# Residual update after the mixer fused over both token halves, with the x_prod, x_new and h_high counts renumbered to match

A Trainium2 kernel in raw Bass, reviewed for correctness before it was run.

## The reference

~~~python
import jax, jax.numpy as jnp
from jax import lax
import numpy as np
D_MODEL = 1024
BATCH = 1
SEQ = 512
DEPTH = 2
DEC_BATCH = 1
DEC_SEQ = 32
PAST_LEN = 512
CHUNK = 64
Q_BLOCK = 128
D_FF = 2816
N_SUB = 3
MLA_HEADS = 8
MLA_NOPE = 64
MLA_ROPE = 32
MLA_V = 64
Q_RANK = 256
KV_RANK = 128
MLA_IN = Q_RANK + KV_RANK + MLA_ROPE
RET_HEADS = 8
RET_DK = 64
RET_DV = 64
RET_IN = 2 * RET_HEADS * RET_DK + 2 * RET_HEADS * RET_DV
D_IN = MLA_IN + RET_IN
D_MIX = MLA_HEADS * MLA_V + RET_HEADS * RET_DV
ROPE_BASE = 10000.0
EPS = 1e-6
MLA_SCALE = (MLA_NOPE + MLA_ROPE) ** -0.5
RET_SCALE = RET_DK ** -0.5
NEG_INF = -1e30
kernel_name = "hybrid_mla_retention_streaming_step"
def rms_norm(x, g=None):
    xf = x.astype(jnp.float32)
    y = xf * lax.rsqrt(jnp.mean(jnp.square(xf), axis=-1, keepdims=True) + EPS)
    if g is not None:
        y = y * g.astype(jnp.float32)
    return y.astype(x.dtype)
def rope(x, pos):
    half = x.shape[-1] // 2
    inv = ROPE_BASE ** (-jnp.arange(half, dtype=jnp.float32) / half)
    ang = pos.astype(jnp.float32)[:, None] * inv[None, :]
    cos = jnp.cos(ang)[:, None, :]
    sin = jnp.sin(ang)[:, None, :]
    xf = x.astype(jnp.float32)
    x1, x2 = xf[..., :half], xf[..., half:]
    return jnp.concatenate([x1 * cos - x2 * sin, x2 * cos + x1 * sin], axis=-1).astype(x.dtype)
def swiglu(h, w1, w3, w2):
    return (jax.nn.silu(h @ w1) * (h @ w3)) @ w2
def modulated_pre(x, g, mods, j):
    return rms_norm(x, g) * (1.0 + mods[:, 3 * j + 1, None]) + mods[:, 3 * j, None]
def gated_post(x, o, g, mods, j, coef):
    return x + coef * mods[:, 3 * j + 2, None] * rms_norm(o, g)
def mla_project(z, pos, q_norm_g, kv_norm_g, w_uq, w_uk):
    b, s, _ = z.shape
    q_lat = rms_norm(z[..., :Q_RANK], q_norm_g)
    kv_lat = rms_norm(z[..., Q_RANK:Q_RANK + KV_RANK], kv_norm_g)
    k_pe = rope(z[..., Q_RANK + KV_RANK:MLA_IN][:, :, None, :], pos)[:, :, 0, :]
    q = (q_lat @ w_uq).reshape(b, s, MLA_HEADS, MLA_NOPE + MLA_ROPE)
    q_pe = rope(q[..., MLA_NOPE:], pos)
    q_abs = jnp.einsum('bshn,rhn->bshr', q[..., :MLA_NOPE],
                       w_uk.reshape(KV_RANK, MLA_HEADS, MLA_NOPE))
    return q_abs, q_pe, kv_lat, k_pe
def mla_attend(q_abs, q_pe, kv_lat, k_pe, q_pos, k_pos):
    s = jnp.einsum('bqhr,bkr->bhqk', q_abs, kv_lat) + jnp.einsum('bqhd,bkd->bhqk', q_pe, k_pe)
    s = s.astype(jnp.float32) * MLA_SCALE
    allowed = (k_pos[None, :] // CHUNK) <= (q_pos[:, None] // CHUNK)
    p = jax.nn.softmax(jnp.where(allowed, s, NEG_INF), axis=-1).astype(kv_lat.dtype)
    return jnp.einsum('bhqk,bkr->bqhr', p, kv_lat)
def mla_output(o_lat, w_uv):
    b, s = o_lat.shape[:2]
    o = jnp.einsum('bshr,rhv->bshv', o_lat, w_uv.reshape(KV_RANK, MLA_HEADS, MLA_V))
    return o.reshape(b, s, MLA_HEADS * MLA_V)
def ret_project(z, pos):
    b, s, _ = z.shape
    hk, hv = RET_HEADS * RET_DK, RET_HEADS * RET_DV
    q = rope(z[..., :hk].reshape(b, s, RET_HEADS, RET_DK), pos)
    k = rope(z[..., hk:2 * hk].reshape(b, s, RET_HEADS, RET_DK), pos) * RET_SCALE
    v = z[..., 2 * hk:2 * hk + hv].reshape(b, s, RET_HEADS, RET_DV)
    g = z[..., 2 * hk + hv:]
    return q, k, v, g
def retention_block(state, q, k, v):
    t = q.shape[1]
    log_g = jnp.log1p(-jnp.exp2(-5.0 - jnp.arange(RET_HEADS, dtype=jnp.float32)))
    n = jnp.arange(t, dtype=jnp.float32)
    diff = n[:, None] - n[None, :]
    decay = jnp.where(diff >= 0.0, jnp.exp(jnp.maximum(diff, 0.0)[None] * log_g[:, None, None]), 0.0)
    qf, kf, vf = q.astype(jnp.float32), k.astype(jnp.float32), v.astype(jnp.float32)
    scores = jnp.einsum('bnhd,bmhd->bhnm', qf, kf) * decay[None]
    o = jnp.einsum('bhnm,bmhv->bnhv', scores, vf)
    cross = jnp.exp((n + 1.0)[:, None] * log_g[None, :])
    o = o + jnp.einsum('bnhd,bhdv->bnhv', qf, state) * cross[None, :, :, None]
    k_dec = kf * jnp.exp((t - 1.0 - n)[:, None] * log_g[None, :])[None, :, :, None]
    new_state = jnp.exp(t * log_g)[None, :, None, None] * state + jnp.einsum('bmhd,bmhv->bhdv', k_dec, vf)
    return new_state, o
def ret_output(o, g):
    b, s = o.shape[:2]
    return rms_norm(o).reshape(b, s, RET_HEADS * RET_DV).astype(g.dtype) * jax.nn.silu(g)
def setup_inputs(seed: int = 0) -> dict:
    key = jax.random.key(seed)
    ks = jax.random.split(key, 24)
    f32 = jnp.float32
    nrm = lambda k, shape, scale: jax.random.normal(k, shape, f32) * scale
    return {
        'x_prompt': nrm(ks[0], (BATCH, SEQ, D_MODEL), 1.0),
        'x_sample': nrm(ks[1], (DEC_BATCH, DEC_SEQ, D_MODEL), 1.0),
        'cache_kv_latent': nrm(ks[2], (DEPTH, DEC_BATCH, PAST_LEN, KV_RANK), 1.0),
        'cache_k_rope': nrm(ks[3], (DEPTH, DEC_BATCH, PAST_LEN, MLA_ROPE), 1.0),
        'state_ret': nrm(ks[4], (DEPTH, DEC_BATCH, RET_HEADS, RET_DK, RET_DV), 0.5),
        'c_prompt': nrm(ks[5], (BATCH, D_MODEL), 1.0),
        'c_sample': nrm(ks[6], (DEC_BATCH, D_MODEL), 1.0),
        'ada_w': nrm(ks[7], (DEPTH, D_MODEL, 3 * N_SUB * D_MODEL), 0.3 * D_MODEL ** -0.5),
        'ada_b': nrm(ks[8], (DEPTH, 3 * N_SUB * D_MODEL), 0.02),
        'norm_pre': 1.0 + nrm(ks[9], (DEPTH, N_SUB, D_MODEL), 0.05),
        'norm_post': 1.0 + nrm(ks[10], (DEPTH, N_SUB, D_MODEL), 0.05),
        'ffn_w1': nrm(ks[11], (DEPTH, 2, D_MODEL, D_FF), D_MODEL ** -0.5),
        'ffn_w3': nrm(ks[12], (DEPTH, 2, D_MODEL, D_FF), D_MODEL ** -0.5),
        'ffn_w2': nrm(ks[13], (DEPTH, 2, D_FF, D_MODEL), D_FF ** -0.5),
        'w_in': nrm(ks[14], (DEPTH, D_MODEL, D_IN), D_MODEL ** -0.5),
        'q_norm': 1.0 + nrm(ks[15], (DEPTH, Q_RANK), 0.05),
        'kv_norm': 1.0 + nrm(ks[16], (DEPTH, KV_RANK), 0.05),
        'w_uq': nrm(ks[17], (DEPTH, Q_RANK, MLA_HEADS * (MLA_NOPE + MLA_ROPE)), Q_RANK ** -0.5),
        'w_uk': nrm(ks[18], (DEPTH, KV_RANK, MLA_HEADS * MLA_NOPE), KV_RANK ** -0.5),
        'w_uv': nrm(ks[19], (DEPTH, KV_RANK, MLA_HEADS * MLA_V), KV_RANK ** -0.5),
        'w_out': nrm(ks[20], (DEPTH, D_MIX, D_MODEL), D_MIX ** -0.5),
    }
def reference(x_prompt, x_sample, cache_kv_latent, cache_k_rope, state_ret, c_prompt, c_sample,
              ada_w, ada_b, norm_pre, norm_post, ffn_w1, ffn_w3, ffn_w2,
              w_in, q_norm, kv_norm, w_uq, w_uk, w_uv, w_out):
    def mixer_prompt(h, l):
        b, s, _ = h.shape
        pos = jnp.arange(s, dtype=jnp.int32)
        z = h @ w_in[l]
        q_abs, q_pe, kv_lat, k_pe = mla_project(z[..., :MLA_IN], pos, q_norm[l], kv_norm[l], w_uq[l], w_uk[l])
        nb = s // Q_BLOCK
        qa = q_abs.reshape(b, nb, Q_BLOCK, MLA_HEADS, KV_RANK).swapaxes(0, 1)
        qp = q_pe.reshape(b, nb, Q_BLOCK, MLA_HEADS, MLA_ROPE).swapaxes(0, 1)
        qpos = pos.reshape(nb, Q_BLOCK)
        o_lat = lax.map(lambda a: mla_attend(a[0], a[1], kv_lat, k_pe, a[2], pos), (qa, qp, qpos))
        o_lat = o_lat.swapaxes(0, 1).reshape(b, s, MLA_HEADS, KV_RANK)
        o_mla = mla_output(o_lat, w_uv[l])
        q, k, v, g = ret_project(z[..., MLA_IN:], pos)
        nc = s // CHUNK
        to_blocks = lambda t: t.reshape(b, nc, CHUNK, *t.shape[2:]).swapaxes(0, 1)
        r0 = jnp.zeros((b, RET_HEADS, RET_DK, RET_DV), jnp.float32)
        r_fin, o_ret = lax.scan(lambda r, xs: retention_block(r, xs[0], xs[1], xs[2]), r0,
                                (to_blocks(q), to_blocks(k), to_blocks(v)))
        o_ret = ret_output(o_ret.swapaxes(0, 1).reshape(b, s, RET_HEADS, RET_DV), g)
        out = jnp.concatenate([o_mla, o_ret], axis=-1) @ w_out[l]
        return out, (kv_lat, k_pe, r_fin.astype(h.dtype))
    def mixer_sample(h, l):
        t = h.shape[1]
        pos = PAST_LEN + jnp.arange(t, dtype=jnp.int32)
        z = h @ w_in[l]
        q_abs, q_pe, kv_lat, k_pe = mla_project(z[..., :MLA_IN], pos, q_norm[l], kv_norm[l], w_uq[l], w_uk[l])
        kv_all = jnp.concatenate([cache_kv_latent[l].astype(kv_lat.dtype), kv_lat], axis=1)
        kpe_all = jnp.concatenate([cache_k_rope[l].astype(k_pe.dtype), k_pe], axis=1)
        k_pos = jnp.arange(PAST_LEN + t, dtype=jnp.int32)
        o_mla = mla_output(mla_attend(q_abs, q_pe, kv_all, kpe_all, pos, k_pos), w_uv[l])
        q, k, v, g = ret_project(z[..., MLA_IN:], pos)
        r_new, o_ret = retention_block(state_ret[l].astype(jnp.float32), q, k, v)
        o_ret = ret_output(o_ret, g)
        out = jnp.concatenate([o_mla, o_ret], axis=-1) @ w_out[l]
        return out, (kv_lat, k_pe, r_new.astype(h.dtype))
    def layer(x, c, l, mixer):
        mods = (jax.nn.silu(c) @ ada_w[l] + ada_b[l]).reshape(c.shape[0], 3 * N_SUB, D_MODEL)
        h = modulated_pre(x, norm_pre[l, 0], mods, 0)
        x = gated_post(x, swiglu(h, ffn_w1[l, 0], ffn_w3[l, 0], ffn_w2[l, 0]), norm_post[l, 0], mods, 0, 0.5)
        h = modulated_pre(x, norm_pre[l, 1], mods, 1)
        o, st = mixer(h, l)
        x = gated_post(x, o, norm_post[l, 1], mods, 1, 1.0)
        h = modulated_pre(x, norm_pre[l, 2], mods, 2)
        x = gated_post(x, swiglu(h, ffn_w1[l, 1], ffn_w3[l, 1], ffn_w2[l, 1]), norm_post[l, 2], mods, 2, 0.5)
        return x, st
    y_prompt, y_sample = x_prompt, x_sample
    lat_p, kpe_p, ret_p, lat_s, kpe_s, ret_s = [], [], [], [], [], []
    for l in range(DEPTH):
        y_prompt, (a, b_, r) = layer(y_prompt, c_prompt, l, mixer_prompt)
        lat_p.append(a); kpe_p.append(b_); ret_p.append(r)
        y_sample, (a, b_, r) = layer(y_sample, c_sample, l, mixer_sample)
        lat_s.append(a); kpe_s.append(b_); ret_s.append(r)
    new_kv_latent_prompt = jnp.stack(lat_p)
    new_k_rope_prompt = jnp.stack(kpe_p)
    new_state_ret_prompt = jnp.stack(ret_p)
    new_kv_latent_sample = jnp.stack(lat_s)
    new_k_rope_sample = jnp.stack(kpe_s)
    new_state_ret_sample = jnp.stack(ret_s)
    return (y_prompt, y_sample, new_kv_latent_prompt, new_k_rope_prompt, new_state_ret_prompt,
            new_kv_latent_sample, new_k_rope_sample, new_state_ret_sample)
_drawn_inputs = setup_inputs
def setup_inputs(seed=0):
    import zlib
    import numpy as np
    out = dict(_drawn_inputs(seed))
    spreads = {}
    factors = {'cache_k_rope': 3.931, 'norm_post': 3.379, 'q_norm': 8.0}
    for name, (base, spread) in spreads.items():
        noise = np.random.default_rng([zlib.crc32(name.encode()), seed]).standard_normal(out[name].shape)
        drawn = base * np.exp(spread * noise) if base else spread * noise
        out[name] = __import__('jax').numpy.asarray(drawn.astype(out[name].dtype))
    for name, factor in factors.items():
        out[name] = (out[name] * factor).astype(out[name].dtype)
    return out
~~~

## The kernel before

This version passed the check below.

Parts that the change does not touch are left out, as marked.

~~~python
from contextlib import ExitStack
import numpy as np
import concourse.bass as bass
from concourse import mybir
F32 = mybir.dt.float32
F32R = mybir.dt.float32r
BF16 = mybir.dt.bfloat16
ALU = mybir.AluOpType
ACT = mybir.ActivationFunctionType
AX = mybir.AxisListType
P = 128
D = 1024
DEPTH = 2
NP_, NS = 512, 32
T = NP_ + NS
HT = T // 2
TW = T + 4
HB = TW - HT
HP = T + 16
PAST = 512
D_FF = 2816
KD = D // P
FT = D_FF // P
HEADS = 8
NOPE, ROPE, VD = 64, 32, 64
Q_RANK, KV_RANK = 256, 128
RDK = 64
EPS = 1e-6
MLA_SCALE = float((NOPE + ROPE) ** -0.5)
RET_SCALE = float(RDK ** -0.5)
NEG = -1e30
DN_T = FT // 2
UP_C = 2 * FT
DN_C = 2 * KD
Z_EARLY = 5
Z_C = Z_EARLY + 16
UQ_C = 2
MIX_C = Z_C + UQ_C + 1 + KD
OUT_C0 = Z_C + UQ_C + 1
RING = (2, 0, 4, 6)
TOK_BANK = (2, 3, 0, 1, 4)
KN_BANK = (6, 7, 2, 3)
V_BANK = ((2, 0), (3, 1), (0, 6), (1, 7))
CH = UP_C + DN_C + MIX_C + UP_C + DN_C
FFN_C = (0, UP_C + DN_C + MIX_C)
MIX_C0 = UP_C + DN_C
assert CH % 2 == 0 and UP_C % 4 == 0 and DN_C % 4 == 0 and MIX_C % 4 == 0
MODS = 9 * KD
ADA_RING = 4
N_SHIFT = 6
LO_SHIFT = 6
FIRST_TILES = 2 * KD - N_SHIFT
SHIFT_COLS = 64
ADA_A = 48
ADA_B = 24
COL_A = 8
COL_B = 4
N_CONST = 8
TRI = 10 * P
ST_AT = [0, 512, 896, 1152]
TOK_AT = [0, P, HT - P]
TOK = len(TOK_AT)
SUM_AT = HT + NS
N_EARLY = 4
SQ = N_EARLY + KD - 1
SUMS = KD - N_EARLY + 3
ITEMS = [("p", 0), ("p", 1), ("s", 0), ("p", 2), ("s", 1), ("p", 3)]
UNITS = [(i, kind, n, j) for i, (kind, n) in enumerate(ITEMS) for j in ((3, 2, 1, 0) if kind == "p" else (0,))]
NU = len(UNITS)
RET_CAST = (2, 4, 6, 10)
FIRST_UNIT = [min(u for u in range(NU) if UNITS[u][0] == i) for i in range(len(ITEMS))]
LAST_UNIT = [max(u for u in range(NU) if UNITS[u][0] == i) for i in range(len(ITEMS))]
# ... lines 73 to 77 left out
def streaming_trunk(nc, a, o):
    ctx = ExitStack()
    with ctx:
        def sb(name, shape, dt=F32):
            return ctx.enter_context(nc.sbuf_tensor(name, shape, dt))
        def overlay(alternatives):
            made, size = {}, 0
            for group in alternatives:
                with ExitStack() as scope:
                    total = 0
                    for item in group:
                        if isinstance(item, list):
                            inner, more = overlay(item)
                            room = "room_" + next(iter(inner))
                            scope.enter_context(nc.sbuf_tensor(room, [P, more // 4], F32))
                            made.update(inner)
                            total += more
                        else:
                            name, shape, dt = item
                            made[name] = scope.enter_context(nc.sbuf_tensor(name, shape, dt))
# ... lines 98 to 100 left out
        def signal(name, per_layer, before=0):
            return Signal(ctx.enter_context(nc.semaphore(name)), per_layer, before)
# ... lines 103 to 186 left out
        ps = ctx.enter_context(nc.psum_tensor("ps", [P, 8, 512], F32))
        def pair(b):
            return ps[:, b:b + 2, 0:HT]
        def biases(b):
            return ps[:, b + 1, HT:HB]
        def halves(t):
            return t.rearrange("p (t n) -> p t n", t=2)
        def by_token(t):
            return ps[:, 5, SUM_AT + t * TOK:SUM_AT + (t + 1) * TOK]
        def c_psum(v):
            return ps[:, 4 + 2 * v:6 + 2 * v, :].rearrange("p b n -> p (b n)")
        landed = [signal(f"landed{i}", 16 * CH // 2) for i in range(2)]
        hi_done = signal("hi_done", CH)
        lo_done = signal("lo_done", CH, 2)
        w_used = signal("w_used", CH, 2)
        ada_landed = [signal(f"ada_landed{i}", 16 * MODS // ADA_RING) for i in range(ADA_RING)]
        ada_done = signal("ada_done", 2 * MODS, 2 * FIRST_TILES)
        columns = signal("columns", COL_A + COL_B, 10)
        c_placed = signal("c_placed", 2)
        x_prod = signal("x_prod", 48)
        x_new = signal("x_new", 48)
        x_sq = signal("x_sq", 24)
        sums = signal("sums", 3 * SUMS, 2)
        sq_added = signal("sq_added", 3 * SQ, 2)
        rooted = signal("rooted", 9)
        inverted = signal("inverted", 9)
        inv_spread = signal("inv_spread", 6)
        h_high = signal("h_high", 78)
        h_ready = signal("h_ready", 54)
        H_AT = (0, 26, 52)
        R_AT = (0, 18, 36)
        up_out = signal("up_out", 4 * FT, 4)
        up_silu = signal("up_silu", 4 * FT)
        up_mul = signal("up_mul", 4 * FT, 4)
        up_hi = signal("up_hi", 2 * FT)
        up_lo = signal("up_lo", 2 * FT, 2)
        half_mm = signal("half_mm", 3)
        half_sq = signal("half_sq", 3)
        half_ev = signal("half_ev", 3)
        out_ev = signal("out_ev", 24)
        out_sq = signal("out_sq", 24)
        z_mul = signal("z_mul", Z_C)
# ... lines 229 to 283 left out
        mla_high = signal("mla_high", 5)
        mla_low = signal("mla_low", 5)
        cache_new = signal("cache_new", 4)
        stored = signal("stored", 16 * 4)
        const_first = signal("const_first", 0)
        const_in = signal("const_in", 0)
        x_in = [signal(f"x_in{i}", 0) for i in range(4)]
        ident_in = signal("ident_in", 0)
        c_spread = signal("c_spread", 0)
        c_kept = signal("c_kept", 0)
        c_col_in = signal("c_col_in", 0)
        c_col_act = signal("c_col_act", 0)
        first_in = [signal(f"first_in{t}", 0) for t in range(FIRST_TILES)]
        shift_in = [signal(f"shift_in{i}", 0) for i in range(N_SHIFT)]
        shift_mm = signal("shift_mm", 0)
        filled = signal("filled", 0)
        y_out = signal("y_out", 0)
        def high_count(l, j, t, m):
            return H_AT[j] + (2 if l or j else 0) + (8 + 2 * m + 2 if t else m + 1)
        def ready_count(l, j, m):
            return R_AT[j] + 2 * m + 4 if l or j else 2 * max(m, LO_SHIFT - 1) + 4
        def x_count(j, t, m):
            return 2 * KD * j + KD * t + m + 1
        def first_tile(t):
            return KD + t if t < KD else N_SHIFT + t - KD
        block = ctx.enter_context(nc.Block())
        @block.sync
        def _(sp):
            def load_ada(tile, slot):
                sp.dma_start(ada_w[:, slot, :], a["ada"][bass.ds(tile, 1)].rearrange("a p n -> p (a n)"))\
                    .then_inc(ada_landed[slot].sem, 16)
            def load_chunk(l, c, slot, src, width):
                sp.wait_ge(lo_done.sem, lo_done.at(l, c - 1))
                sp.dma_start(raw[:, slot, 0:width], src.rearrange("a p n -> p (a n)"))\
                    .then_inc(landed[slot].sem, 16)
            def load_first_ada(t):
                sp.dma_start(ada_first[:, t, :], a["ada"][bass.ds(first_tile(t), 1)].rearrange("a p n -> p (a n)"))\
                    .then_inc(first_in[t].sem, 16)
            def load_shift(f):
                sp.dma_start(ada_first[:, FIRST_TILES + f, :], a["ada_first"][bass.ds(f, 1)].rearrange("a p n -> p (a n)"))\
                    .then_inc(shift_in[f].sem, 16)
# ... lines 325 to 424 left out
            for m in range(KD):
                sp.wait_ge(x_new.sem, x_new.at(DEPTH - 1, x_count(2, 1, m)))
                sp.dma_start(o["y"][:, m, :], x[:, m, :]).then_inc(y_out.sem, 16)
            sp.wait_ge(y_out.sem, 16 * KD)
            sp.wait_ge(stored.sem, stored.at(DEPTH, 0))
        @block.gpsimd
        def _(pool):
# ... lines 432 to 438 left out
            def add_square(l, j, m, buf):
                pool.wait_ge(out_sq.sem, out_sq.at(l, j * KD + m + 1))
                pool.wait_ge(sq_added.sem, sq_added.at(l, j * SQ + N_EARLY + m))
                pool.tensor_tensor(squares[:, :], squares[:, :], tmp_s[:, buf, :], ALU.add).then_inc(sq_added.sem, 1)
            def add_first_squares(l, j):
                pool.wait_ge(out_sq.sem, out_sq.at(l, j * KD + 2))
                pool.tensor_tensor(squares[:, :], tmp_s[:, 0, :], tmp_s[:, 1, :], ALU.add).then_inc(sq_added.sem, 2)
            def add_x_squares(l, j, m):
                pool.wait_ge(x_sq.sem, x_sq.at(l, j * KD + m + 1))
                if m == 1:
                    pool.tensor_tensor(squares[:, :], tmp_s[:, 0, :], tmp_s[:, 1, :], ALU.add).then_inc(sq_added.sem, 2)
                else:
                    pool.wait_ge(sq_added.sem, sq_added.at(l, j * SQ + m))
# ... lines 452 to 477 left out
            for l in range(DEPTH):
# ... lines 479 to 483 left out
                for n in range(4):
                    pool.wait_ge(ret_prod.sem, ret_prod.at(l, n + 2))
                    pool.tensor_tensor(ret_v[:, n, :], ret_v[:, n, :], ret_g[:, n, :], ALU.mult).then_inc(ret_gate.sem, 1)
                for n in range(4):
                    pool.wait_ge(ret_high.sem, ret_high.at(l, n + 1))
# ... lines 489 to 499 left out
        def _(pe):
# ... lines 501 to 517 left out
            def first_high(chunk):
                for t, w_t in enumerate((HT, HB)):
# ... lines 520 to 522 left out
                    for k in range(KD):
# ... lines 524 to 527 left out
                        for w in range(2):
                            if t == 0 and k == 0:
                                pe.wait_ge(lo_done.sem, lo_done.at(0, chunk + w + 1))
                            pe.matmul(ps[:, 2 * w + t, 0:w_t], w_hi[:, w, k * P:(k + 1) * P], h_hi[:, k, n],
# ... lines 532 to 534 left out
            def tile3(bank, slot, kk, hi, lo, start, stop, second=HT):
# ... lines 536 to 542 left out
                for t in range(2):
                    n = slice(t * HT, t * HT + width[t])
                    last = pe.matmul(ps[:, bank + t, 0:width[t]], wl, hi[:, n], start=False, stop=stop)
                return last
            def add_squares(src, bank, start, stop, mat):
                for t in range(2):
                    last = pe.matmul(ps[:, bank + t, 0:HT], mat[:, :], src[:, t * HT:(t + 1) * HT],
                                     start=start, stop=stop)
                return last
            def token_sums(src, t, start, stop):
                for b, at in enumerate(TOK_AT):
                    last = pe.matmul(by_token(t)[:, b:b + 1], src[:, t * HT + at:t * HT + at + P], ones[:, 0:1],
                                     start=start and b == 0, stop=stop, skip_group_check=True)
                return last
            def half_sums(l, j, t):
                if t == 0:
# ... lines 559 to 567 left out
                token_sums(tmp_s[:, 1, :], t, False, True).then_inc(sums.sem, 1)
            def spread(l, j, t):
                pe.wait_ge(inverted.sem, inverted.at(l, 3 * j + 2 + t))
                for b in range(2):
                    c = t * TOK + b
                    pe.transpose(ps[:, 4 + t, b * P:(b + 1) * P], tok_inv[:, c:c + 1].to_broadcast([P, P]), ident[:, :])
                c = t * TOK + 2
                pe.transpose(ps[:, 4 + t, HT - NS:HT], tok_inv[P - NS:P, c:c + 1].to_broadcast([NS, P]),
                             ident[P - NS:P, P - NS:P]).then_inc(inv_spread.sem, 1)
            def first_tiles(l, j, chunk):
                post = (l, j - 1) if j else (l - 1, 2)
                if (l, j) == (0, 0):
                    first_high(chunk)
                for w in range(2 if l or j else 0):
                    pe.wait_ge(lo_done.sem, lo_done.at(l, chunk + w + 1))
                    for k in range(KD):
                        if w == 0 and k == (0 if j == 2 else 1):
                            half_sums(*post, 1)
                        if w == 0 and k == 5:
                            spread(*post, 1)
                        if w == 0:
                            pe.wait_ge(h_high.sem, h_high.at(l, high_count(l, j, 0, k)))
                        pe.matmul(ps[:, 2 * w, 0:HT], w_hi[:, w, k * P:(k + 1) * P], h_hi[:, k, 0:HT],
                                  start=k == 0, stop=False)
                        pe.matmul(ps[:, 2 * w, 0:HT], w_lo[:, w, k * P:(k + 1) * P], h_hi[:, k, 0:HT],
                                  start=False, stop=False)
                for k in range(KD if l or j else 0):
                    pe.wait_ge(h_high.sem, h_high.at(l, high_count(l, j, 1, k)))
                    for w in range(2):
                        pe.matmul(ps[:, 2 * w + 1, 0:HB], w_hi[:, w, k * P:(k + 1) * P], h_hi[:, k, HT:HT + HB],
                                  start=k == 0, stop=False)
                        pe.matmul(ps[:, 2 * w + 1, 0:HB], w_lo[:, w, k * P:(k + 1) * P], h_hi[:, k, HT:HT + HB],
                                  start=False, stop=False)
                for w in range(2):
                    for k in range(KD):
                        if w == 0:
                            pe.wait_ge(h_ready.sem, h_ready.at(l, ready_count(l, j, k)))
                        for t, w_t in enumerate((HT, HB)):
                            n = slice(t * HT, t * HT + w_t)
                            last = pe.matmul(ps[:, 2 * w + t, 0:w_t], w_hi[:, w, k * P:(k + 1) * P], h_lo[:, k, n],
                                             start=False, stop=k == KD - 1)
                        if w == 0 and k % 2:
                            if k == KD - 1:
                                last.then_inc(w_used.sem, 1)
# ... lines 612 to 640 left out
            def out_tiles(l, j, chunk0, per_tile, chunk_tiles, operand, ready):
                def tile(m, mm, first):
                    if not first:
                        pe.wait_ge(out_ev.sem, out_ev.at(l, j * KD + m - 1))
                    k = 0
                    for q in range(per_tile):
# ... lines 647 to 663 left out
            def last_tile(l, j, chunk0, per_tile, chunk_tiles, operand):
                pe.wait_ge(out_ev.sem, out_ev.at(l, j * KD + KD - 2))
                n0 = chunk0 + (KD - 1) * per_tile
                last_k = per_tile * chunk_tiles - 1
# ... lines 668 to 697 left out
            def mixer(l):
# ... lines 699 to 953 left out
                def operand(k):
                    return (ret_hi[:, k, :], ret_lo[:, k, :]) if k < 4 else (mla_hi[:, k - 4, :], mla_lo[:, k - 4, :])
                out_tiles(l, 1, MIX_C0 + OUT_C0, 1, KD, operand, ready)
            pe.wait_ge(c_col_act.sem, 1)
# ... lines 958 to 967 left out
        def _(act):
# ... lines 969 to 979 left out
            def root_of(l, sig, n, bank, count):
                nc.scalar.activation(halves(root[:, :]), pair(bank), ACT.Sqrt, bias=eps[:, 0:1],
                                     scale=1.0 / count).then_inc(sig.sem, 1)
            def token_root(t):
                n = slice(t * TOK, (t + 1) * TOK)
                nc.scalar.activation(tok_root[:, n], by_token(t), ACT.Sqrt, bias=eps[:, 0:1], scale=1.0 / D)\
                    .then_inc(rooted.sem, 1)
            def scaled(l, j, t, m):
                if l or j:
                    act.wait_ge(x_new.sem, x_new.at(l, x_count(j - 1, t, m)))
                elif t == 0:
                    act.wait_ge(x_in[m // 2].sem, 16)
                for v, n in ((0, slice(HT, NP_)), (1, slice(NP_, T))) if t else ((0, slice(0, HT)),):
                    nc.scalar.activation(h_hi[:, m, n], x[:, m, n], ACT.Copy, scale=mul_pre[:, j, v, m:m + 1])\
                        .then_inc(h_high.sem, 1)
            def shift_columns(l, j):
                act.wait_ge(columns.sem, columns.at(l, COL_A if j else 0))
                for v in range(2):
                    c = 3 * j * KD
                    nc.scalar.copy(h_hi[:, :, T + 2 * v:T + 2 * v + 2],
                                   mods[:, v, c:c + KD].unsqueeze(2).to_broadcast([P, KD, 2])).then_inc(h_high.sem, 1)
            def last_tile(l, j, chunk0, per_tile, o_buf, pre):
                in_u = per_tile == 2
                ahead = 5 if in_u else 2
                if pre is not None:
                    pre_l, pre_j, chunk = pre
                act.wait_ge(half_mm.sem, half_mm.at(l, j + 1))
                act.wait_ge(sq_added.sem, sq_added.at(l, j * SQ + N_EARLY + KD - 2))
                nc.scalar.activation(tmp_s[:, 1, 0:HT], ps[:, 2, 0:HT], ACT.Square).then_inc(half_sq.sem, 1)
                act.wait_ge(columns.sem, columns.at(l, (2, COL_A, COL_A + 2)[j]))
                nc.scalar.activation(o_buf[:, KD - 1, 0:HT], ps[:, 2, 0:HT], ACT.Copy,
                                     scale=mul_post[:, j, 0, KD - 1:KD]).then_inc(half_ev.sem, 1)
                act.wait_ge(sums.sem, sums.at(l, (j + 1) * SUMS - 1))
                token_root(0)
                if pre is not None:
                    high(pre_l, chunk, 0, KD * P)
                    if in_u:
                        shift_columns(pre_l, pre_j)
                        for m in range(ahead):
                            scaled(pre_l, pre_j, 0, m)
                act.wait_ge(w_used.sem, w_used.at(l, chunk0 + KD * per_tile))
                nc.scalar.activation(tmp_s[:, 1, HT:T], ps[:, 3, 0:HT], ACT.Square).then_inc(out_sq.sem, 1)
                if pre is not None and in_u:
                    high(pre_l, chunk + 1, 1, KD * P)
                if pre is not None and not in_u:
                    shift_columns(pre_l, pre_j)
                    for m in range(ahead):
                        scaled(pre_l, pre_j, 0, m)
                act.wait_ge(sums.sem, sums.at(l, (j + 1) * SUMS))
                token_root(1)
                if pre is not None and not in_u:
                    high(pre_l, chunk + 1, 1, KD * P)
                n = NP_ - HT
                nc.scalar.activation(o_buf[:, KD - 1, HT:NP_], ps[:, 3, 0:n], ACT.Copy,
                                     scale=mul_post[:, j, 0, KD - 1:KD])
                nc.scalar.activation(o_buf[:, KD - 1, NP_:T], ps[:, 3, n:HT], ACT.Copy,
                                     scale=mul_post[:, j, 1, KD - 1:KD]).then_inc(out_ev.sem, 1)
                if pre is not None:
                    for m in range(ahead, KD):
                        scaled(pre_l, pre_j, 0, m)
                    pre_scale(pre_l, pre_j, chunk)
            def pre_scale(l, j, next_chunk):
                def squared(m):
                    if m < 2:
                        act.wait_ge(sums.sem, sums.at(l, j * SUMS))
                    elif m < N_EARLY + 2:
                        act.wait_ge(sq_added.sem, sq_added.at(l, j * SQ + max(2, m - 1)))
                    else:
                        act.wait_ge(sums.sem, sums.at(l, j * SUMS + m - N_EARLY - 1))
                    nc.scalar.activation(tmp_s[:, m % 2, :], x[:, m, :], ACT.Square).then_inc(x_sq.sem, 1)
                if l or j:
                    for m in range(KD):
                        scaled(l, j, 1, m)
                        if m >= 3:
                            squared(m - 3)
                    for m in range(KD - 3, KD):
                        squared(m)
                else:
                    high(l, next_chunk + 1, 1, KD * P)
                    act.wait_ge(columns.sem, 6)
                    for t in range(2):
                        for m in range(KD):
                            scaled(l, j, t, m)
                    shift_columns(l, j)
                    act.wait_ge(ada_done.sem, 2 * FIRST_TILES)
                    for v in range(2):
                        nc.scalar.copy(c_all[:, v, :], c_psum(v)).then_inc(c_kept.sem, 1)
                    for m in range(KD):
                        squared(m)
                high(l, next_chunk + 2, 0, KD * P)
                act.wait_ge(sums.sem, sums.at(l, (j + 1) * SUMS - 2))
                root_of(l, rooted, 2 * j, 6, D)
                high(l, next_chunk + 3, 1, KD * P)
            def up(l, s):
                base = FFN_C[s]
                def tile(i, f, last_width, ahead=True):
                    n = s * FT + i * 2 + f
                    for k in range(2) if ahead else ():
                        high_at(l, base, i * 2 + f + 1, k, last_width if f else KD * P)
                    act.wait_ge(up_out.sem, up_out.at(l, 2 * n + 1))
# ... lines 1080 to 1083 left out
                    nc.scalar.copy(u_hi[:, bass.ds(i * 2 + f, 1), :].rearrange("p a n -> p (a n)"),
                                   tmp_v[:, f, :]).then_inc(up_hi.sem, 1)
                tile(0, 0, KD * P, ahead=False)
                tile(0, 1, KD * P)
                with act.Fori(1, FT // 2 - 1) as i:
# ... lines 1089 to 1091 left out
                tile(FT // 2 - 1, 1, DN_T * P)
            def out_tiles(l, j, chunk0, per_tile, chunk_tiles, o_buf):
                nc.scalar.activation(eps_root[:, :], eps[:, :], ACT.Sqrt)
                def tile(m, mm, i2):
                    if i2 is not None and per_tile == 2:
                        for k in range(2):
                            high_at(l, chunk0, m + 1, k, chunk_tiles * P)
# ... lines 1099 to 1101 left out
                    act.wait_ge(sq_added.sem, sq_added.at(l, j * SQ + N_EARLY + m - 1))
                    nc.scalar.activation(halves(tmp_s[:, mm, :]), pair(2 * mm), ACT.Square).then_inc(out_sq.sem, 1)
                    act.wait_ge(columns.sem, columns.at(l, (2, COL_A, COL_A + 2)[j]))
                    for t in range(2):
                        n = NP_ - t * HT if t else HT
                        nc.scalar.activation(o_buf[:, m, t * HT:t * HT + n], ps[:, 2 * mm + t, 0:n], ACT.Copy,
                                             scale=mul_post[:, j, 0, m:m + 1])
                    nc.scalar.activation(o_buf[:, m, NP_:T], ps[:, 2 * mm + 1, NP_ - HT:HT], ACT.Copy,
                                         scale=mul_post[:, j, 1, m:m + 1]).then_inc(out_ev.sem, 1)
                for i in range(KD // 2 - 1):
                    for mm in range(2):
# ... lines 1113 to 1122 left out
            def mixer(l):
# ... lines 1124 to 1159 left out
                for n in range(8):
                    if n % 4 == 3:
                        used(l, MIX_C0 + Z_C + n // 4)
                    else:
                        act.wait_ge(uq_mm.sem, uq_mm.at(l, n - n // 4 + 1))
                    nc.scalar.copy(halves(uq_dst[n]), pair(RING[n % 4])).then_inc(uq_ev.sem, 1)
                for n in range(5):
                    act.wait_ge(tok_mm.sem, tok_mm.at(l, n + 1))
# ... lines 1168 to 1274 left out
        def _(dve):
            v_ = nc.vector
            GROUPS = (slice(0, NP_), slice(NP_, T))
# ... lines 1278 to 1285 left out
            def first_dots(t, done, v):
# ... lines 1287 to 1292 left out
                n = t % ADA_RING
                v_.tensor_tensor_reduce(junk[done % 2], ada_first[:, t, :], c_psum(v), 1.0, 0.0, ALU.mult, ALU.add,
                                        acc[:, v, n:n + 1]).then_inc(ada_done.sem, 1)
            def first_mods(t, count):
                dve.wait_ge(ada_done.sem, 2 * (t + count))
                n = first_tile(t)
                for v in range(2):
                    v_.tensor_tensor(mods[:, v, n:n + count], acc[:, v, 0:count], ada_b[:, n:n + count], ALU.add)\
                        .then_inc(columns.sem, 1)
            def ada_group(l, land_n, n0, done0, first_ffn=False):
                b0 = l * MODS + 16 + done0
                for t in range(ADA_RING):
# ... lines 1305 to 1308 left out
                    for v in range(2):
                        dve.wait_ge(ada_done.sem, ada_done.at(l, 2 * done0 + (2 * t + v - 1)))
                        v_.tensor_tensor_reduce(junk[v], ada_w[:, t, :], c_psum(v), 1.0,
                                                ada_b[:, b0 + t:b0 + t + 1], ALU.mult, ALU.add,
                                                mods[:, v, n0 + t:n0 + t + 1]).then_inc(ada_done.sem, 1)
            def pre_columns(l, j, layer_of):
                for v in range(2):
                    c = (3 * j + 1) * KD
                    v_.scalar_tensor_tensor(out=mul_pre[:, j, v, :], in0=mods[:, v, c:c + KD], scalar=1.0,
                                            in1=g_pre[:, bass.ds(layer_of * 3 * KD + j * KD, KD)],
                                            op0=ALU.add, op1=ALU.mult).then_inc(columns.sem, 1)
            def post_columns(l, j):
                for v in range(2):
                    c = (3 * j + 2) * KD
                    v_.scalar_tensor_tensor(out=mul_post[:, j, v, :], in0=mods[:, v, c:c + KD],
                                            scalar=1.0 if j == 1 else 0.5,
                                            in1=g_post[:, bass.ds(l * 3 * KD + j * KD, KD)],
                                            op0=ALU.mult, op1=ALU.mult).then_inc(columns.sem, 1)
            def turn_over(post, pre):
                if post is not None:
                    l, j, o_buf = post
                    def invert(t):
                        dve.wait_ge(rooted.sem, rooted.at(l, 3 * j + 2 + t))
                        n = slice(t * TOK, (t + 1) * TOK)
                        v_.reciprocal(tok_inv[:, n], tok_root[:, n]).then_inc(inverted.sem, 1)
                    for t in range(2):
                        n = slice(t * HT, (t + 1) * HT)
                        invert(t)
                        dve.wait_ge(inv_spread.sem, inv_spread.at(l, 2 * j + t + 1))
                        for m in range(KD):
                            if t == 0 and m == KD - 1:
                                dve.wait_ge(half_ev.sem, half_ev.at(l, j + 1))
                            else:
                                dve.wait_ge(out_ev.sem, out_ev.at(l, j * KD + m + 1))
                            c = x_count(j, t, m)
                            prod = ps[:, 6 + m % 2, 0:HT]
                            if t or m >= 2:
                                dve.wait_ge(x_new.sem, x_new.at(l, c - 2))
                            v_.tensor_tensor(prod, o_buf[:, m, n], ps[:, 4 + t, 0:HT], ALU.mult).then_inc(x_prod.sem, 1)
                            dve.wait_ge(x_prod.sem, x_prod.at(l, c))
                            v_.tensor_tensor(x[:, m, n], x[:, m, n], prod, ALU.add).then_inc(x_new.sem, 1)
                if pre is not None:
                    l, j = pre
                    first = not (l or j)
                    def low_shift():
                        dve.wait_ge(columns.sem, columns.at(l, COL_A if j else 0))
                        dve.wait_ge(h_high.sem, h_high.at(l, 3 * KD + 2 if first else H_AT[j] + 2))
                        for v in range(2):
                            c = 3 * j * KD
# ... lines 1358 to 1363 left out
                    for m in range(KD):
                        if first and m == 4:
                            dve.wait_ge(shift_mm.sem, 1)
                            for v in range(2):
                                v_.tensor_tensor(mods[:, v, 0:N_SHIFT], ps[:, 3, v:N_SHIFT * SHIFT_COLS:SHIFT_COLS],
                                                 ada_b[:, 0:N_SHIFT], ALU.add).then_inc(columns.sem, 1)
                        if first and m == LO_SHIFT:
                            low_shift()
                        if first and m % 2 == 0:
                            dve.wait_ge(x_in[m // 2].sem, 16)
                        dve.wait_ge(h_high.sem, h_high.at(l, high_count(l, j, 1, m)))
                        for v, n in enumerate(GROUPS):
                            v_.scalar_tensor_tensor(out=h_lo[:, m, n], in0=x[:, m, n], scalar=mul_pre[:, j, v, m:m + 1],
                                                    in1=h_hi[:, m, n].bitcast(F32), op0=ALU.mult, op1=ALU.subtract)\
                                .then_inc(h_ready.sem, 1)
                    dve.wait_ge(rooted.sem, rooted.at(l, 3 * j + 1))
                    v_.reciprocal(rinv[:, :], root[:, :]).then_inc(inverted.sem, 1)
            def ffn(l, s):
                with dve.Fori(0, FT // 2) as i:
                    for f in range(2):
# ... lines 1384 to 1386 left out
                        dve.wait_ge(w_used.sem, w_used.at(l, FFN_C[s] + i * 4 + 2 * f + 1))
                        v_.tensor_tensor(halves(tmp_s[:, f, :]), pair(4 * f), halves(rinv[:, :]), ALU.mult)
                        v_.tensor_copy(wide_s[:, f, T:TW], biases(4 * f)).then_inc(up_out.sem, 1)
                        dve.wait_ge(up_lo.sem, up_lo.at(l, n - 1))
# ... lines 1391 to 1395 left out
                        for v, at in enumerate(GROUPS):
                            v_.scalar_tensor_tensor(out=wide_v[:, f, at], in0=wide_v[:, f, at],
                                                    scalar=wide_v[:, f, T + 2 * v:T + 2 * v + 1], in1=wide_s[:, f, at],
                                                    op0=ALU.add, op1=ALU.mult).then_inc(up_mul.sem, 1)
                        dve.wait_ge(up_hi.sem, up_hi.at(l, n + 1))
                        at = bass.ds(i * 2 + f, 1)
# ... lines 1402 to 1426 left out
            def mixer(l):
# ... lines 1428 to 1445 left out
                for k in range(2):
                    v_.scalar_tensor_tensor(out=tmp_v[:, k, :], in0=zq[:, k, :], scalar=gains[:, k:k + 1], in1=root[:, :],
                                            op0=ALU.mult, op1=ALU.mult).then_inc(q_scaled.sem, 1)
                z_scaled(5)
                invert_latent(1)
                z_scaled(6)
                v_.scalar_tensor_tensor(out=kv[:, :], in0=kv[:, :], scalar=gains[:, 2:3], in1=root[:, :],
                                        op0=ALU.mult, op1=ALU.mult).then_inc(kv_ready.sem, 1)
                for k in range(2):
                    dve.wait_ge(q_high.sem, q_high.at(l, k + 1))
# ... lines 1456 to 1498 left out
                v_.tensor_tensor(q_cross[:, :, :, :], ret_q[:, :, 512:T].unsqueeze(2).to_broadcast([P, 4, 2, NS]),
                                 cross[:, :, :, :], ALU.mult).then_inc(ss_mul.sem, 1)
                dve.wait_ge(kt_mm.sem, kt_mm.at(l, 1))
                v_.tensor_tensor(k_toks[:, :, :].rearrange("p g (h d) -> p (g h) d", h=2),
# ... lines 1503 to 1511 left out
                def decayed(n):
# ... lines 1513 to 1517 left out
                    v_.tensor_tensor(ret_st[i % 2][:, :, ST_AT[b]:ST_AT[b] + w], ps[:, 2 * (b % 2):2 * (b % 2) + 2, 0:w],
                                     decay[:, 2 * i:2 * i + 2, 0:w], ALU.mult).then_inc(rs_mul.sem, 1)
                def head_inverse(n, t):
                    if t == 0:
# ... lines 1522 to 1528 left out
                for i in range(4):
# ... lines 1530 to 1551 left out
                    for hh in range(2):
                        r = slice(64 * hh, 64 * hh + 64)
                        v_.tensor_copy(state_p[r, i, :], ps[r, 5, hh * VD:(hh + 1) * VD]).then_inc(st_ev.sem, 1)
                        v_.scalar_tensor_tensor(out=state_in[r, i, :], in0=state_in[r, i, :],
                                                scalar=state_decay[r, i:i + 1],
                                                in1=ps[r, 5, P + hh * VD:P + (hh + 1) * VD],
                                                op0=ALU.mult, op1=ALU.add).then_inc(st_ev.sem, 1)
                    if i == 0:
                        sample = tmp_s[:, 1, P:P + 4 * NS]
# ... lines 1561 to 1563 left out
                        v_.tensor_tensor(ret_v[:, :, 512:T], ret_v[:, :, 512:T],
                                         sample.rearrange("p (a n) -> p a n", a=4), ALU.mult).then_inc(ret_prod.sem, 1)
                dve.wait_ge(ro_mm.sem, ro_mm.at(l, 4))
                v_.tensor_copy(cache_kv[:, PAST:T], kv[:, 512:T]).then_inc(cache_new.sem, 1)
                v_.tensor_copy(cache_pe[:, PAST:T], kpe[:, 512:T]).then_inc(cache_new.sem, 1)
                dve.wait_ge(rope.sem, rope.at(l, 57))
                for g in range(2):
                    v_.tensor_tensor(q_pes[:, g, :, :], q_pe[:, g, 512:T].unsqueeze(1).to_broadcast([P, 4, NS]),
                                     own_head[:, :, :], ALU.mult).then_inc(cache_new.sem, 1)
                def stats(t, u, width):
                    return t[:, 2 * (u % 2):2 * (u % 2) + width]
                def maximum(u):
# ... lines 1576 to 1581 left out
                    else:
                        width = 1
                        v_.tensor_reduce(stats(row_max, u, 1), pair(bank), AX.XY, ALU.max).then_inc(sc_max.sem, 1)
                    dve.wait_ge(sc_max.sem, sc_max.at(l, 2 * u + 1))
                    v_.tensor_scalar(stats(neg_max, u, width), stats(row_max, u, width), -MLA_SCALE, None, ALU.mult)\
# ... lines 1587 to 1657 left out
OUTS = {"y": (P, KD, T), "kv": (DEPTH, P, T), "kpe": (DEPTH, ROPE, T),
# ... lines 1659 to 1688 left out
def kernel(**inputs):
# ... lines 1690 to 1692 left out
    L = DEPTH
# ... lines 1694 to 1714 left out
    cols = [np.arange(q0, pe0), np.tile(pe0 + np.arange(ROPE), 4), np.tile(pe0 + swap, 4)]
# ... lines 1716 to 1742 left out
    a["cache_pe"] = np.tile(pe.transpose(0, 2, 1), (1, 4, 1))
# ... lines 1744 to 1746 left out
    ins = {n: nc.dram_tensor(f"in_{n}", arrays[f"in_{n}"].shape, F32, kind="ExternalInput").ap() for n in a}
    outs = {n: nc.dram_tensor(f"out_{n}", shape, F32, kind="ExternalOutput").ap() for n, shape in OUTS.items()}
# ... lines 1749 to 1760 left out
~~~

## The change

After the mixer, the Vector engine used to update the residual stream half by half: 16 multiplies and 16 adds of width HT, each half gated on its own spread of the inverse norm. This version inverts both halves first, waits once for both spreads, and then does one multiply and one add per model tile over `pair(4)` and `pair(6)`, which halves the instruction count for that step. The ScalarE scaling for the second FFN is interleaved half by half to follow, TensorE spreads the second half earlier, `x_prod`, `x_new` and `x_count` are renumbered from 48 to 40 per layer, and `high_count` is renumbered for j=2.

~~~diff
--- before.py
+++ after.py
@@ -202,10 +202,10 @@
         ada_landed = [signal(f"ada_landed{i}", 16 * MODS // ADA_RING) for i in range(ADA_RING)]
         ada_done = signal("ada_done", 2 * MODS, 2 * FIRST_TILES)
         columns = signal("columns", COL_A + COL_B, 10)
         c_placed = signal("c_placed", 2)
-        x_prod = signal("x_prod", 48)
-        x_new = signal("x_new", 48)
+        x_prod = signal("x_prod", 40)
+        x_new = signal("x_new", 40)
         x_sq = signal("x_sq", 24)
         sums = signal("sums", 3 * SUMS, 2)
         sq_added = signal("sq_added", 3 * SQ, 2)
         rooted = signal("rooted", 9)
@@ -298,13 +298,15 @@
         shift_mm = signal("shift_mm", 0)
         filled = signal("filled", 0)
         y_out = signal("y_out", 0)
         def high_count(l, j, t, m):
+            if j == 2:
+                return H_AT[j] + 2 + 3 * m + (3 if t else 1)
             return H_AT[j] + (2 if l or j else 0) + (8 + 2 * m + 2 if t else m + 1)
         def ready_count(l, j, m):
             return R_AT[j] + 2 * m + 4 if l or j else 2 * max(m, LO_SHIFT - 1) + 4
         def x_count(j, t, m):
-            return 2 * KD * j + KD * t + m + 1
+            return (0, 2 * KD, 3 * KD)[j] + (0 if j == 1 else KD * t) + m + 1
         def first_tile(t):
             return KD + t if t < KD else N_SHIFT + t - KD
         block = ctx.enter_context(nc.Block())
         @block.sync
@@ -582,9 +584,9 @@
                     pe.wait_ge(lo_done.sem, lo_done.at(l, chunk + w + 1))
                     for k in range(KD):
                         if w == 0 and k == (0 if j == 2 else 1):
                             half_sums(*post, 1)
-                        if w == 0 and k == 5:
+                        if w == 0 and k == (0 if j == 2 else 5):
                             spread(*post, 1)
                         if w == 0:
                             pe.wait_ge(h_high.sem, h_high.at(l, high_count(l, j, 0, k)))
                         pe.matmul(ps[:, 2 * w, 0:HT], w_hi[:, w, k * P:(k + 1) * P], h_hi[:, k, 0:HT],
@@ -999,9 +1001,9 @@
                     nc.scalar.copy(h_hi[:, :, T + 2 * v:T + 2 * v + 2],
                                    mods[:, v, c:c + KD].unsqueeze(2).to_broadcast([P, KD, 2])).then_inc(h_high.sem, 1)
             def last_tile(l, j, chunk0, per_tile, o_buf, pre):
                 in_u = per_tile == 2
-                ahead = 5 if in_u else 2
+                ahead = 5 if in_u else 0
                 if pre is not None:
                     pre_l, pre_j, chunk = pre
                 act.wait_ge(half_mm.sem, half_mm.at(l, j + 1))
                 act.wait_ge(sq_added.sem, sq_added.at(l, j * SQ + N_EARLY + KD - 2))
@@ -1022,10 +1024,8 @@
                 if pre is not None and in_u:
                     high(pre_l, chunk + 1, 1, KD * P)
                 if pre is not None and not in_u:
                     shift_columns(pre_l, pre_j)
-                    for m in range(ahead):
-                        scaled(pre_l, pre_j, 0, m)
                 act.wait_ge(sums.sem, sums.at(l, (j + 1) * SUMS))
                 token_root(1)
                 if pre is not None and not in_u:
                     high(pre_l, chunk + 1, 1, KD * P)
@@ -1034,9 +1034,9 @@
                                      scale=mul_post[:, j, 0, KD - 1:KD])
                 nc.scalar.activation(o_buf[:, KD - 1, NP_:T], ps[:, 3, n:HT], ACT.Copy,
                                      scale=mul_post[:, j, 1, KD - 1:KD]).then_inc(out_ev.sem, 1)
                 if pre is not None:
-                    for m in range(ahead, KD):
+                    for m in range(ahead, KD if in_u else 0):
                         scaled(pre_l, pre_j, 0, m)
                     pre_scale(pre_l, pre_j, chunk)
             def pre_scale(l, j, next_chunk):
                 def squared(m):
@@ -1048,8 +1048,10 @@
                         act.wait_ge(sums.sem, sums.at(l, j * SUMS + m - N_EARLY - 1))
                     nc.scalar.activation(tmp_s[:, m % 2, :], x[:, m, :], ACT.Square).then_inc(x_sq.sem, 1)
                 if l or j:
                     for m in range(KD):
+                        if j == 2:
+                            scaled(l, j, 0, m)
                         scaled(l, j, 1, m)
                         if m >= 3:
                             squared(m - 3)
                     for m in range(KD - 3, KD):
@@ -1330,9 +1332,22 @@
                     def invert(t):
                         dve.wait_ge(rooted.sem, rooted.at(l, 3 * j + 2 + t))
                         n = slice(t * TOK, (t + 1) * TOK)
                         v_.reciprocal(tok_inv[:, n], tok_root[:, n]).then_inc(inverted.sem, 1)
-                    for t in range(2):
+                    if j == 1:
+                        for t in range(2):
+                            invert(t)
+                        dve.wait_ge(inv_spread.sem, inv_spread.at(l, 2 * j + 2))
+                        for m in range(KD):
+                            dve.wait_ge(out_ev.sem, out_ev.at(l, j * KD + m + 1))
+                            c = x_count(j, 1, m)
+                            if m:
+                                dve.wait_ge(x_new.sem, x_new.at(l, c - 1))
+                            v_.tensor_tensor(pair(6), halves(o_buf[:, m, 0:T]), pair(4), ALU.mult).then_inc(x_prod.sem, 1)
+                            dve.wait_ge(x_prod.sem, x_prod.at(l, c))
+                            v_.tensor_tensor(halves(x[:, m, 0:T]), halves(x[:, m, 0:T]), pair(6), ALU.add)\
+                                .then_inc(x_new.sem, 1)
+                    for t in range(2 if j != 1 else 0):
                         n = slice(t * HT, (t + 1) * HT)
                         invert(t)
                         dve.wait_ge(inv_spread.sem, inv_spread.at(l, 2 * j + t + 1))
                         for m in range(KD):
~~~

## The check

The check is the build for the chip, then a run in the instruction-level simulator with its race detector on. The run must end, and the outputs must be finite and agree with the reference within bounds. The ways it can end:

A. it passes
B. a data race: two accesses to the same memory (SBUF, PSUM or DRAM) that nothing orders, a PSUM bank conflict among them
C. a semaphore race: a wait that different increments can meet, or an increment or clear that is not ordered with a wait and can change what the wait sees
D. deadlock or hang: instructions wait on each other for ever, whether the build finds the cycle, the simulator stops, or the run times out
E. NaN or inf turns up in an output or on the way
F. wrong values: finite, but they differ from the reference by more than the check allows
G. a read of memory that was never written or still holds another tile's data, or an access out of bounds
H. the build refuses the kernel: no space, an operand or instruction that the hardware rules do not allow, or a check of the builder such as low-precision accumulation
I. the chip stops the program with an error

## The review, before the run

**Counts of `x_new` and `x_prod`.** One layer now increments 16 (j=0), 8 (j=1) and 16 (j=2), which is 40 and matches `signal("x_new", 40)`. For j = 0, 1, 2 `x_count` gives bases 0, 16 and 24. The fused loop counts 17..24 and the j=2 loop 25..40, all correct. The final `sp.wait_ge(x_new.sem, x_new.at(DEPTH - 1, x_count(2, 1, m)))` reaches 80, which is the true total.

**`x_count` with j = -1.** This place deserves the least trust. `scaled` waits on `x_new.at(l, x_count(j - 1, t, m))` under `if l or j`. At the layer boundary l=1 and j=0, so it calls `x_count(-1, t, m)`.
- The old formula was linear. `2 * KD * j` gave -16, and `at(1, -16 + 8t + m + 1)` was 48 - 16 + 8t + m + 1 = 33.., exactly layer 0's j=2 updates.
- The new formula indexes a tuple. `(0, 2 * KD, 3 * KD)[-1]` is 24 in Python, so the wait becomes 40 + 24 + 8t + m + 1 = 65...
- The value needed is 24 + 8t + m + 1 = 25... The target is one whole layer (40) too high and names layer 1's own last update.

**What stands still.** In layer 0's last FFN tile `in_u` is true, so ScalarE runs `token_root(0)`, `shift_columns`, then `scaled(1, 0, 0, 0)`, which waits for `x_new >= 65`.
- The Vector engine can finish the t=0 half and bring `x_new` to 32. Then `invert(1)` waits on `rooted`, which only `token_root(1)` raises, and that sits behind the stalled ScalarE wait.
- Even without that knot, layer 0 ends at 40. Layer 1 cannot begin its FFN without `h_high` from this same `scaled`. Nothing else increments `x_new`, so the wait is never met.
- `Signal.at` is not shown, but the old version needs it to be linear in l for the -16 to work.

**`high_count` for j=2.** ScalarE order is 2 shift increments, then per m one (t=0) and two (t=1). This gives 52+2+3m+1 and 52+2+3m+3, as coded, and 26 in total. Safe. For j=0 and j=1 the order is unchanged.

**Banks 6 and 7.** `pair(6)` is written by the multiply and read by the add after `x_prod`. It is rewritten after `x_new.at(l, c - 1)`. TensorE's later sums into these banks follow its waits on every t=1 `h_high`, which follow the last `x_new`. Safe.

**Banks 4 and 5.** Both spreads are complete at `inv_spread.at(l, 4)`. The token sums in bank 5 sit from column `SUM_AT` = 304, outside 0:272. ScalarE's read of them is ordered before the second spread through `rooted` and `inverted`. Safe.

**Spread moved to k=0 for j=2.** `half_sums(*post, 1)` still comes first. `token_root(1)` no longer stands behind any `scaled` in this path, so the sums, root, inverse, spread chain closes without needing `h_high`. Safe in layer 0.

**`o_buf` last tile.** The `half_ev` wait is gone for j=1, but `out_ev` for m=7 is raised by a later ScalarE instruction, in the order the old t=1 half already relied on. Safe.

**Operands.** Each new VectorE instruction has one PSUM input and one SBUF input. The Trainium skill's PSUM page allows at most one PSUM tensor input, and this meets it. Shapes are [P, 2, 272] on all sides, fp32 in PSUM. Safe.

**Numerics.** The arithmetic is the same products and sums in the same order per element. No change.

Layer 0 through its mixer and into its second FFN looks properly ordered, so no race should come before the stall at the layer boundary.

Chances: A 2%, B 2%, C 1%, D 92%, E 0.5%, F 1%, G 0.5%, H 0.5%, I 0.5%.

Forecast: D

## The result

The version deadlocked.

~~~text
DeadlockException: Deadlock detected!
simulate(): machine quiescent with 48 timeline(s) still parked — deadlock:
  core 0 I-11633: parked on SemWait { wait: SyncWait { sync_type: semaphore, id: 113, ant_name: Some("x_new"), wait_mode: sem_ge_imm, wait_value: Some(65), wait_reg: None }, receive_overhead_ns: 8 }
  core 0 I-11635: parked on DeviceAcquire { device: Engine { engine: Activation, component: WAIT_STAGE }, role: OTHER, parts: DeviceParts { mask: 65535, mode: 0 } }
  core 0 I-11637: parked on DeviceAcquire { device: Engine { engine: Activation, component: WAIT_STAGE }, role: OTHER, parts: DeviceParts { mask: 65535, mode: 0 } }
  core 0 I-11639: parked on DeviceAcquire { device: Engine { engine: Activation, component: WAIT_STAGE }, role: OTHER, parts: DeviceParts { mask: 65535, mode: 0 } }
  core 0 I-11641: parked on DeviceAcquire { device: Engine { engine: Activation, component: WAIT_STAGE }, role: OTHER, parts: DeviceParts { mask: 65535, mode: 0 } }
  core 0 I-11643: parked on DeviceAcquire { device: Engine { engine: Activation, component: WAIT_STAGE }, role: OTHER, parts: DeviceParts { mask: 65535, mode: 0 } }
  core 0 I-11645: parked on DeviceAcquire { device: Engine { engine: Activation, component: WAIT_STAGE }, role: OTHER, parts: DeviceParts { mask: 65535, mode: 0 } }
  core 0 I-1299: parked on SemWait { wait: SyncWait { sync_type: semaphore, id: 102, ant_name: Some("hi_done"), wait_mode: sem_ge_imm, wait_value: Some(154), wait_reg: None }, receive_overhead_ns: 35 }
  core 0 I-1300: parked on DeviceAcquire { device: Engine { engine: Pool, component: WAIT_STAGE }, role: OTHER, parts: DeviceParts { mask: 65535, mode: 0 } }
  core 0 I-14156: parked on SemWait { wait: SyncWait { sync_type: semaphore, id: 117, ant_name: Some("rooted"), wait_mode: sem_ge_imm, wait_value: Some(9), wait_reg: None }, receive_overhead_ns: 7 }
  core 0 I-14159: parked on DeviceAcquire { device: Engine { engine: DVE, component: WAIT_STAGE }, role: OTHER, parts: DeviceParts { mask: 65535, mode: 0 } }
  core 0 I-15526: parked on SemWait { wait: SyncWait { sync_type: semaphore, id: 103, ant_name: Some("lo_done"), wait_mode: sem_ge_reg, wait_value: None, wait_reg: Some("SP_tmp_602") }, receive_overhead_ns: 0 }
  core 0 I-6065: parked on DeviceAcquire { device: Engine { engine: PE, component: WAIT_STAGE }, role: OTHER, parts: DeviceParts { mask: 65535, mode: 0 } }
  core 0 I-6065: parked on SemWait { wait: SyncWait { sync_type: semaphore, id: 120, ant_name: Some("h_high"), wait_mode: sem_ge_imm, wait_value: Some(81), wait_reg: None }, receive_overhead_ns: 29 }
[cut]
~~~

## The repair

A later version passed the same check. Against the failing version:

~~~diff
--- before.py
+++ after.py
@@ -299,19 +299,19 @@
         filled = signal("filled", 0)
         y_out = signal("y_out", 0)
         def high_count(l, j, t, m):
             if j == 2:
                 return H_AT[j] + 2 + 3 * m + (3 if t else 1)
             return H_AT[j] + (2 if l or j else 0) + (8 + 2 * m + 2 if t else m + 1)
         def ready_count(l, j, m):
             return R_AT[j] + 2 * m + 4 if l or j else 2 * max(m, LO_SHIFT - 1) + 4
         def x_count(j, t, m):
-            return (0, 2 * KD, 3 * KD)[j] + (0 if j == 1 else KD * t) + m + 1
+            return (0, 2 * KD, 3 * KD, -2 * KD)[j] + (0 if j == 1 else KD * t) + m + 1
         def first_tile(t):
             return KD + t if t < KD else N_SHIFT + t - KD
         block = ctx.enter_context(nc.Block())
         @block.sync
         def _(sp):
             def load_ada(tile, slot):
                 sp.dma_start(ada_w[:, slot, :], a["ada"][bass.ds(tile, 1)].rearrange("a p n -> p (a n)"))\
                     .then_inc(ada_landed[slot].sem, 16)
             def load_chunk(l, c, slot, src, width):
~~~

## Why

**The fault.** `scaled` gates each tile on the previous residual update with `act.wait_ge(x_new.sem, x_new.at(l, x_count(j - 1, t, m)))` under `if l or j`. At the start of layer 1, j is 0, so the stage passed to `x_count` is -1.

The old formula was linear: `2 * KD * j` gave -16. With 48 updates per layer the target was 48 - 16 + 1 = 33 for t=0 and m=0. That was layer 0's first update of stage 2.

The change put the bases in a tuple: `(0, 2 * KD, 3 * KD)[j]`. Python reads index -1 as the last entry, 24. With 40 updates per layer the target becomes 40 + 24 + 0 + 0 + 1 = 65, the tool's `wait_value: Some(65)` on `x_new`. The update that should be awaited is number 24 + 1 = 25. The target is one layer too high and names the first stage-2 update of layer 1.

**Code order of the engines.**
- ScalarE, in `last_tile` for layer 0, stage 2: `token_root(0)`, `high(pre_l, chunk, 0, KD * P)`, `shift_columns`, then `scaled(pre_l, pre_j, 0, m)` for five tiles. Only after these come `high(pre_l, chunk + 1, 1, KD * P)` and `token_root(1)`.
- VectorE, in `turn_over` for stage 2: the eight updates of t=0, then `invert(1)`, which waits on `rooted`.
- TensorE, in `first_tiles` for layer 1: at k=0 the wait on `h_high`. `half_sums(*post, 1)` follows at k=1, and `spread(*post, 1)` at k=5.

**Who waits for whom.** ScalarE stops at 65. VectorE has brought `x_new` to 24 + 8 = 32 and stops at `rooted` 3*2 + 2 + 1 = 9, which `token_root(1)` would raise behind the stalled wait. TensorE stops at `h_high` 78 + 2 + 1 = 81, which the stalled `scaled` would raise. Both values stand in the message.

`hi_done` 154 is also consistent. A layer has CH = 152 chunks, so 154 needs the second chunk of layer 1, and `high(pre_l, chunk + 1, 1, KD * P)`, which converts it, stands behind the stalled wait.

If VectorE could finish layer 0, `x_new` would still reach only 40. Update 41 onward needs layer 1's first FFN, which needs the `h_high` that this wait holds back.

**The repair.** Its one changed line appends an entry: `(0, 2 * KD, 3 * KD, -2 * KD)[j]`. Index -1 now selects -16. The t=0 targets become 40 - 16 + m + 1 = 25 to 32, and the t=1 targets 33 to 40. These are exactly layer 0's stage-2 updates. Targets 25 to 29, taken before `token_root(1)`, need only the t=0 half, so the order closes.

Indices 0, 1 and 2 select the same entries as before. This cures the fault: the wait is kept and names the right update. The repaired version passed, so the fused loop, the renumbered `high_count`, the earlier spread and the 40-count signals are not the cause.

**Not settled.** `Signal.at` and the calls of `last_tile` and `turn_over` are left out. The linear form of `at` and the place of the stalled call are inferred, though 65, 9 and 81 all agree with them. The list of parked timelines is cut.

## On a chip

It would hang on a chip as well: ScalarE would wait for a value of `x_new` that only its own later work can bring about. This rests on the increments and waits in the code; the Trainium skill's page on debugging hangs lists an unsatisfiable set of semaphore waits as a cause of kernel hangs. No chip run is shown.

## The review in hindsight

The review was right in letter, line and number. The deciding step was to evaluate `x_count` at the one argument outside the new table, the layer boundary: "`(0, 2 * KD, 3 * KD)[-1]` is 24 in Python, so the wait becomes 40 + 24 + 8t + m + 1 = 65...". It then laid out the code order around the wait, with `token_root(1)` behind `scaled`. It also showed that layer 0 ends at 40, so that no timing could rescue the wait. The message shows the same 65, and VectorE held at `rooted`, as predicted.

It also used the old version's passing as evidence about the omitted `Signal.at`: the old -16 only worked if `at` is linear in the layer.

One small inaccuracy: it says the target "names layer 1's own last update". Number 65 is 40 + 25, the first of the sixteen stage-2 updates of layer 1; the last is 80. The conclusion does not depend on it.

The review did not name TensorE's stop at `h_high` 81, which lies at k=0 ahead of the second half's sums. That is a further link in the same knot and not a different cause.

## What to carry to other kernels

When a linear count formula is replaced by a table lookup, list every caller and the whole range of the index, including "previous stage" calls such as `j - 1` at the first stage of a later layer. An index of -1 into a Python tuple wraps round to the last entry without an error, so the build can accept a wait that names the wrong update. Compute the old and the new target at that boundary as absolute semaphore values. Then check that the new one names the update that the reader needs, since a target too low lets the read start early, and compare it with the highest value the producer can reach before the waiting engine moves on.
